# A change to a kernel

A Trainium2 kernel in raw Bass. Each change is traced through the code before it is run; then its result is given, and at the end why.

## The inputs

From the reference program:

~~~python
D_MODEL = 1024
BATCH = 1
SEQ = 512
DEPTH = 2
EPS = 1e-6
MLA_HEADS = 4
MLA_NOPE = 128
MLA_ROPE = 64
MLA_V = 128
MLA_Q_RANK = 384
MLA_KV_RANK = 256
MLA_ROPE_BASE = 10000.0
Q_BLOCK = 128
GLA_HEADS = 4
GLA_DK = 32
GLA_DV = 64
GLA_GATE_RANK = 16
GLA_GATE_NORM = 16.0
GLA_CHUNK = 64
RET_HEADS = 4
RET_DK = 32
RET_DV = 64
RET_CHUNK = 64
RET_ROPE_BASE = 10000.0
D_MIX = MLA_HEADS * MLA_V + GLA_HEADS * GLA_DV + RET_HEADS * RET_DV
IN_SIZES = (MLA_Q_RANK, MLA_KV_RANK, MLA_ROPE,
            GLA_HEADS * GLA_DK, GLA_HEADS * GLA_DK, GLA_HEADS * GLA_DV, GLA_GATE_RANK, GLA_HEADS * GLA_DV,
            RET_HEADS * RET_DK, RET_HEADS * RET_DK, RET_HEADS * RET_DV, RET_HEADS * RET_DV)
D_IN = sum(IN_SIZES)
D_FF = 2816
CONV_W = 3
DEPTH_2 = 1
HEAD_DIM = 64
BRANCH_WIDTH = D_MODEL // 2
A_GROUPS = ((128, 1), (512, 4), (2048, 16))
A_HEADS = BRANCH_WIDTH // HEAD_DIM
B_HEADS = BRANCH_WIDTH // HEAD_DIM
B_KV_HEADS = B_HEADS // 4
M_HEADS = 4
N_MEM = 256
def setup_inputs(seed=0):
    out = dict(first_inputs(seed))
    for name, value in second_inputs(seed + 1).items():
        if name != "x":
            out[name + "_2"] = value
    return out
def setup_inputs(seed=0):
    import zlib
    import numpy as np
    out = dict(_drawn_inputs(seed))
    spreads = {}
    factors = {'mla_q_norm': 3.836,
     'gla_b_gate': 8.0,
     'gla_out_norm': 7.28,
     'ret_out_norm': 7.267,
     'ffn_norm': 2.8,
     'ffn_conv_b': 3.773,
     'q_norm_2': 8.0,
     'k_norm_2': 8.0,
     'g_mem_2': 4.842}
    for name, (base, spread) in spreads.items():
        noise = np.random.default_rng([zlib.crc32(name.encode()), seed]).standard_normal(out[name].shape)
        drawn = base * np.exp(spread * noise) if base else spread * noise
        out[name] = __import__('jax').numpy.asarray(drawn.astype(out[name].dtype))
    for name, factor in factors.items():
        out[name] = (out[name] * factor).astype(out[name].dtype)
    return out
~~~

## The kernel

This version passes the check below. Parts that the changes do not touch are left out, as marked.

~~~python
import math
from collections import defaultdict
from contextlib import ExitStack
from functools import partial
import numpy as np
import concourse.bass as bass
from concourse import mybir
F32 = mybir.dt.float32
F32R = mybir.dt.float32r
BF16 = mybir.dt.bfloat16
U8 = mybir.dt.uint8
ALU = mybir.AluOpType
# ... lines 13 to 18 left out
KD = D // P
# ... lines 20 to 49 left out
CREDIT = {"w_split": 2, "tile_done": 1, "x_down": 1, "sq_sum": KD}
def constants():
# ... lines 52 to 61 left out
    sel = [np.zeros((P, P), f) for _ in range(2)]
# ... lines 63 to 104 left out
def build(nc, A, out, PER):
    ctx = ExitStack()
    sems = {}
    def sem(name):
        if name not in sems:
            sems[name] = ctx.enter_context(nc.semaphore(name))
        return sems[name]
    with ctx:
        def sb(name, shape, dt=F32):
            return ctx.enter_context(nc.sbuf_tensor(name, shape, dt))
        x_t = sb("x_t", [P, KD, S])
        w_raw = sb("w_raw", [P, 2, 2048])
        w_hi, w_lo = sb("w_hi", [P, 2, 2048], F32R), sb("w_lo", [P, 2, 2048], F32R)
# ... lines 118 to 181 left out
        gt_hi, gt_lo = at("gt_hi", 0, [P, 4, S], F32R), at("gt_lo", 8, [P, 4, S], F32R)
# ... lines 183 to 214 left out
        fulls2 = [at("full0", 90, [P, S])[:], at("full1", 94, [P, S])[:]]
# ... lines 216 to 221 left out
        def upto(eng, name, k=None):
            k = count[name] if k is None else k
            return layer[eng] * PER.get(name, 0) + CREDIT.get(name, 0) + k
        def tick(name, by=1):
            count[name] += by
            return by
# ... lines 228 to 231 left out
        def wsrc(name, l, c0, n, k0=0, k=None):
# ... lines 233 to 255 left out
        def two(name, c0, n=256, k0=0, k=None):
            return (k or A[name].shape[1] // P, [(0, wsrc(name, 0, c0, n, k0, k))])
        def second_chunks():
            out = []
            for hp in range(4):
                for gi in range(A_GROUPS):
                    c0 = (gi * A_HEADS + 2 * hp) * HD
                    out.append((KD, [(0, wsrc("w_in_2", 0, AQ + c0, P)), (P, wsrc("w_in_2", 0, AK + c0, P))]))
                if hp == 0:
# ... lines 265 to 267 left out
            def merge(br, b):
                for m in range(4):
                    out.append(two("w_in_2", MG + b * D + m * 256))
                    out.append(two(br, m * 256))
            out.extend(two("w_in_2", BQ + i * 256) for i in range(3))
            gate(GA)
            merge("w_br_a_2", 0)
# ... lines 275 to 277 left out
            merge("w_br_b_2", 1)
            gate(GM)
            merge("w_br_m_2", 2)
            out.extend(two("w_out_2", i * 256) for i in range(4))
            return out
        second = second_chunks()
        C2_V = 3
        C2_QK = 6
        C2_BQ = C2_QK + 12
        C2_GA = C2_BQ + 3
        C2_MA = C2_GA + 2
        C2_GB = C2_MA + 8
        C2_MQ = C2_GB + 2
        C2_KV = C2_MQ + 2
        C2_MB = C2_KV + 4
        C2_GM = C2_MB + 8
        C2_MM = C2_GM + 2
        C2_OUT = C2_MM + 8
        assert len(second) == C2_OUT + 4
        bank2 = [0 if C2_QK + 3 <= t // 2 < C2_GA else
                 (0, 3)[t % 2] if C2_GA <= t // 2 < C2_MQ or C2_MB <= t // 2 < C2_MM else t % 4
                 for t in range(2 * len(second))]
# ... lines 300 to 307 left out
        def mla_groups():
            groups = []
            for t in range(NT):
                insts = []
                for h in range(HEADS):
                    L, lo = (t + 1) * P, 64 * (h % 2)
                    q0 = t * P
                    score = [(0, L, qn[:, h, q0:q0 + P], kn[:, h, 0:L], True, False),
                             (0, L, qr[lo:lo + 64, h // 2, q0:q0 + P], kr[lo:lo + 64, 0:L], False, True)]
# ... lines 317 to 324 left out
        def a_pairs():
            pairs = []
            for hp in range(A_HEADS // 2):
                buf = qk[:, hp % 2]
                for r in range(RES):
                    own = slice(r * P, r * P + P)
                    score = [(0, S, lambda lo, b=buf, o=own: (b[lo:lo + 64, 0, o], b[lo:lo + 64, 1, :]))]
                    for gi in (1, 2):
                        score.append((S + (gi - 1) * P, P,
                                      lambda lo, b=buf, o=own, g=gi: (b[lo:lo + 64, 2 * g, o], b[lo:lo + 64, 2 * g + 1, o])))
                    pv = []
                    for e in range(2):
                        vcol = lambda gi: slice((gi * A_HEADS + 2 * hp + e) * HD, (gi * A_HEADS + 2 * hp + e + 1) * HD)
# ... lines 338 to 340 left out
        def b_pairs():
            pairs = []
            for hp in range(B_HEADS // 2):
                j = hp // 2
                for r in range(RES):
                    score = [(0, S, lambda lo, hp=hp, j=j, r=r: (q_b[lo:lo + 64, hp, r * P:r * P + P], k_b[lo:lo + 64, j, :]))]
# ... lines 347 to 351 left out
        def m_groups():
            groups = []
            for r in range(RES):
                insts = []
                for h in range(M_HEADS):
                    score = [(0, N_MEM, q_m[:, h, r * P:r * P + P], km[:, h, :], True, True)]
                    insts.append(Inst(N_MEM, score, None, [vm[:, c, h * P:h * P + P] for c in range(2)], h * P, P))
                groups.append((insts, o_br[:, r, :].rearrange("p (h d) -> p h d", h=M_HEADS)))
            return groups
# ... lines 361 to 372 left out
        def att_pe(pe, groups, probs, probs_t, fill={}, early={}, roped={}):
            base, obase = att_base["pe"], att_base["pe_o"]
            insts = [i for g_, _ in groups for i in g_]
# ... lines 376 to 393 left out
            def values(i):
# ... lines 395 to 398 left out
                for k, v in enumerate(it.pv):
# ... lines 400 to 405 left out
            for i in range(n):
# ... lines 407 to 413 left out
                if i in fill:
                    fill[i]()
# ... lines 416 to 418 left out
        def att_act(act, groups, pr, pt, fill={}):
            base = att_base["act"]
            insts = [i for g_, _ in groups for i in g_]
# ... lines 422 to 427 left out
            for i, it in enumerate(insts):
# ... lines 429 to 433 left out
                if i:
                    copy(i - 1)
                    if i - 1 in fill:
                        fill[i - 1]()
            copy(len(insts) - 1)
            if len(insts) - 1 in fill:
                fill[len(insts) - 1]()
            att_base["act"] += len(insts)
        def att_dve(dve, groups, fill={}, early={}):
            base, vbase = att_base["dve"], att_base["dve_pv"]
            insts = [i for g_, _ in groups for i in g_]
            banks = score_banks(insts)
            size = len(groups[0][0])
            def norm(q):
                dve.wait_ge(sem("pv"), upto(dve, "pv", vbase + (q + 1) * size))
                c = 16 + (q * size) % 16
                r = stats[:, 32:32 + size]
                dve.reciprocal(r, stats[:, c:c + size]).then_inc(sem("rinv"), tick("rinv"))
                dve.wait_ge(sem("rinv"), upto(dve, "rinv"))
                it = groups[q][0][0]
                src = ps[:, O_BANK, it.o_col:it.o_col + size * it.o_width].rearrange("p (h d) -> p h d", h=size)
                dve.tensor_tensor(groups[q][1], src, r.unsqueeze(2).to_broadcast([P, size, it.o_width]),
                                            ALU.mult).then_inc(sem("o_norm"), tick("o_norm"))
                dve.wait_ge(sem("o_norm"), upto(dve, "o_norm"))
            for i, it in enumerate(insts):
                dve.wait_ge(sem("score"), upto(dve, "score", base + i + 1))
                if it.mask is not None:
                    c0, table = it.mask
                    n = table.shape[-1]
                    part = wide_ps(banks[i % len(banks)], c0 + n)[:, c0:c0 + n]
                    dve.tensor_tensor(part, part, table, ALU.add).then_inc(sem("masked"), tick("masked"))
                    dve.wait_ge(sem("masked"), upto(dve, "masked"))
                if i - 2 in early:
                    early[i - 2]()
                c = i % 16
                dve.tensor_reduce(stats[:, c:c + 1], wide_ps(banks[i % len(banks)], it.width), AX.X, ALU.max,
                                            negate=True).then_inc(sem("nmax"), tick("nmax"))
                dve.wait_ge(sem("nmax"), upto(dve, "nmax"))
                if i - 2 in fill:
                    fill[i - 2]()
                if i % size == 1 and i > 1:
                    norm(i // size - 1)
            norm(len(groups) - 1)
            for i in (len(insts) - 2, len(insts) - 1):
                if i in fill:
                    fill[i]()
            att_base["dve"] += len(insts)
            att_base["dve_pv"] += len(insts)
        def pair_pe(pe, pairs, bank, ring, probs, probs_t, inv, fill={}, early=None, roped={}):
# ... lines 483 to 523 left out
            def slot(k):
                for f in fill.get(k, ()):
# ... lines 526 to 542 left out
        def pair_act(act, pairs, bank, pr, pt, norm, fill={}):
# ... lines 544 to 562 left out
            def slot(k):
                for f in fill.get(k, ()):
# ... lines 565 to 580 left out
        def pair_dve(dve, pairs, bank, inv, norm, fill={}):
            base, hbase = att_base["dve"], att_base["dve_pair"]
            def reduce(p, e):
                i, n = base + 2 * p + e, pairs[p].width
                c = (2 * p + e) % 16
                part = wide_ps(bank(p, e), n)
                dve.wait_ge(sem("score"), upto(dve, "score", i + 1))
                if pairs[p].mask is not None:
                    dve.tensor_tensor(part, part, pairs[p].mask, ALU.add).then_inc(sem("masked"), tick("masked"))
                    dve.wait_ge(sem("masked"), upto(dve, "masked"))
                dve.tensor_reduce(stats[:, c:c + 1], part, AX.X, ALU.max, negate=True).then_inc(sem("nmax"), tick("nmax"))
# ... lines 592 to 606 left out
            def slot(k):
                for f in fill.get(k, ()):
# ... lines 609 to 628 left out
        def norm_sq(act, tiles, buf):
            for k, t in enumerate(tiles):
                act.activation(buf[k], t, ACT.Square).then_inc(sem("sq"), tick("sq"))
                act.wait_ge(sem("sq"), upto(act, "sq"))
        def norm_stat(pe, first, tiles, bank, weights=None):
            for i, t in enumerate(tiles):
                pe.wait_ge(sem("sq"), upto(pe, "sq", first + i + 1))
                n = t.shape[-1]
                ins = pe.matmul(ps[:, bank, 0:n], weights if weights is not None else ones[:, :], t,
                                start=(i == 0), stop=(i == len(tiles) - 1))
            ins.then_inc(sem("stat"), tick("stat"))
        def sum_stat(pe, k):
            pe.wait_ge(sem("sq_sum"), upto(pe, "sq_sum", k))
            pe.matmul(ps[:, STAT_BANK, :], ones[:, :], rms_a[:], start=True, stop=True).then_inc(sem("stat"), tick("stat"))
        def norm_factor(act, first, bank, dim, dst):
            act.wait_ge(sem("stat"), upto(act, "stat", first + 1))
            n = dst.shape[-1]
            act.activation(dst, ps[:, bank, 0:n], ACT.Ln, bias=eps[:, 0:1], scale=1.0 / dim).then_inc(sem("log_ms"), tick("log_ms"))
            act.wait_ge(sem("log_ms"), upto(act, "log_ms"))
            act.activation(dst, dst, ACT.Exp, scale=-0.5).then_inc(sem("rms"), tick("rms"))
            act.wait_ge(sem("rms"), upto(act, "rms"))
        def parts_act(act, first, hi, fulls, start=0):
            for k, t in enumerate(hi, start):
# ... lines 652 to 658 stand in the diff
                dve.tensor_tensor(lo[k], fulls[k % 2], hi[k].bitcast(F32), ALU.subtract).then_inc(sem("h_lo"), tick("h_lo"))
                dve.wait_ge(sem("h_lo"), upto(dve, "h_lo"))
            for k in range(n):
# ... lines 662 to 667 stand in the diff
                if k == 0:
                    dve.wait_ge(sem("rms"), upto(dve, "rms", stat_no + 1))
                dve.scalar_tensor_tensor(dst, tiles[k], gain[:, k:k + 1], factor, ALU.mult, ALU.mult).then_inc(sem("h_full"), tick("h_full"))
                dve.wait_ge(sem("h_full"), upto(dve, "h_full"))
            return full
        def product(pe, dst, lhs, rhs, order, first=True, last=True, ready=None):
            for j, k in enumerate(order):
                (lh, ll), (rh, rl) = lhs(k), rhs(k)
                if ready is not None:
                    pe.wait_ge(sem("h_lo"), upto(pe, "h_lo", ready + j + 1))
                pe.matmul(dst, lh, rh, start=first and j == 0, stop=False)
                pe.matmul(dst, lh, rl, start=False, stop=False)
                ins = pe.matmul(dst, ll, rh, start=False, stop=last and j == len(order) - 1)
            return ins
        def features(pe, slot, half, K, hi, lo, bank, cols=P, n=S, k0=0, first=True, last=True, ready=None, order=None):
            wh, wl = slot_view(w_hi, slot, K), slot_view(w_lo, slot, K)
            c = slice(half * P, half * P + cols)
            return product(pe, ps[0:cols, bank, 0:n], lambda k: (wh[:, k, c], wl[:, k, c]),
                           lambda k: (hi[:, k0 + k, :], lo[:, k0 + k, :]), order or range(K), first, last, ready)
        def two_tiles(pe, slot, K, hi, lo, banks, widths, ready, order=None, before={}, turn=None):
            wh, wl = slot_view(w_hi, slot, K), slot_view(w_lo, slot, K)
            order = order or range(K)
            for j, k in enumerate(order):
# ... lines 691 to 693 left out
                for half in range(2):
                    c, dst = slice(half * P, half * P + widths[half]), ps[0:widths[half], banks[half], :]
                    last = j == len(order) - 1
                    pe.matmul(dst, wh[:, k, c], hi[:, k, :], start=j == 0, stop=False)
                    pe.matmul(dst, wh[:, k, c], lo[:, k, :], start=False, stop=False)
                    ins = pe.matmul(dst, wl[:, k, c], hi[:, k, :], start=False, stop=last)
                    if last:
                        ins.then_inc(sem("tile_done"), tick("tile_done"))
        def tokens(pe, slot, half, K, hi, lo, bank, tiles=(0, 1), c0=0, n=256, ready=None):
            wh, wl = slot_view(w_hi, slot, K), slot_view(w_lo, slot, K)
            for j, t in enumerate(tiles):
                ins = product(pe, ps[:, bank, j * n:j * n + n],
                              lambda k: (hi[:, k, t * P:t * P + P], lo[:, k, t * P:t * P + P]),
# ... lines 707 to 709 left out
        SLOT_A = [(0, 0, 1, 2, 2, 3, 4, 4, 5, 6, 6, 7), range(8, 20), range(20, 32),
                  (32, 33, 34, 35, 36, 37, 39, 40, 42, 43, 45, 46)]
        UNITS_B = [(k, part) for k in range(4, 16) for part in ((0, 1) if k % 4 < 2 else (None,))]
        SLOTS_B = sorted([3 * p + 1 for p in range(PAIRS - 1)] + [3 * p + 2 for p in (3, 7, 11)])
        SLOT_B = dict(zip(SLOTS_B, UNITS_B))
        def slots(*pairs_):
            out = defaultdict(list)
            for k, f in pairs_:
                out[k].append(f)
            return out
        FILL_M = {k: k for k in range(16)}
# ... lines 721 to 728 left out
        x1 = [qk[:, j // 6, j % 6] for j in range(KD)]
        fulls3 = [qk[:, 1, 2], qk[:, 1, 3]]
        heads16 = lambda t, d: t.rearrange("p t (h d) -> p (t h) d", d=d)
        SPLIT_K = [K for K, _ in layer_chunks(0)] + [KD, KD]
# ... lines 733 to 738 left out
        def _(sp):
# ... lines 740 to 748 left out
            def load(c, slot, parts, K):
                sp.wait_ge(sem("w_split"), upto(sp, "w_split", c - 1))
                for c0, src in parts:
                    n = src.shape[-1]
                    sp.dma_start(slot_view(w_raw, slot, K)[:, :, c0:c0 + n], src).then_inc(sem(f"w_loaded{slot}"), 16)
            with sp.Fori(0, DEPTH) as l:
                layer[sp] = l
                for c, (K, parts) in enumerate(layer_chunks(l)):
# ... lines 757 to 760 left out
                with sp.Fori(0, KF // 2) as i:
                    for s in range(2):
                        f = 2 * i + s
                        sp.wait_ge(sem("w_split"), upto(sp, "w_split", C_UP + f - 1))
                        for half in range(2):
                            src = A["ffn_w_up"][bass.ds(l, 1), :, bass.ds(f * P + half * FF, P)]
                            sp.dma_start(slot_view(w_raw, s, KD)[:, :, half * P:half * P + P],
                                         src.rearrange("a (k p) n -> p (a k) n", p=P)).then_inc(sem(f"w_loaded{s}"), 16)
                with sp.Fori(0, 2) as i:
                    for j in range(6):
                        m, kg = 2 * i + j // 3, j % 3
                        sp.wait_ge(sem("w_split"), upto(sp, "w_split", C_DOWN + 6 * i + j - 1))
                        K = DOWN_K[kg]
                        for k0 in (0, K // 2):
                            src = A["ffn_w_down"][bass.ds(l, 1), (8 * kg + k0) * P:(8 * kg + k0 + K // 2) * P, bass.ds(m * 256, 256)]
                            sp.dma_start(slot_view(w_raw, j % 2, K)[:, k0:k0 + K // 2, :],
# ... lines 777 to 779 left out
            def swap_halves(hp, j, t):
                n = 6 * hp + j
# ... lines 782 to 786 left out
                for b in range(4):
                    sp.dma_start(swapped[32 * b:32 * b + 32, (n + 2) % 4], qk[32 * (b ^ 1):32 * (b ^ 1) + 32, hp % 2, j]).then_inc(
                        sem(f"swapped{n % 4}"), 16)
            for c, (K, parts) in enumerate(second):
# ... lines 791 to 795 left out
                if c == C2_MA:
# ... lines 797 to 802 left out
                for hp in range(4):
                    first = C2_QK + 3 * hp if hp else 0
                    if first <= c - 2 < first + 3:
                        for j in (2 * (c - 2 - first), 2 * (c - 2 - first) + 1):
                            swap_halves(hp, j, 2 * first + j)
# ... lines 808 to 814 left out
        def _(pool):
            pool.memset(slot_view(w_raw, 0, KD)[:, :, P + ROPE + GATE_RANK:256], 0.0).then_inc(sem("w_split"), 1)
            pool.memset(ones[:], 1.0).then_inc(sem("w_split"), 1)
            pool.wait_ge(sem("w_split"), 2)
# ... lines 819 to 827 left out
            def split(c, slot, K):
                n = K * 256
                pool.wait_ge(sem("w_high"), upto(pool, "w_high", c + 1))
                pool.tensor_tensor(w_lo[:, slot, 0:n], w_raw[:, slot, 0:n], w_hi[:, slot, 0:n].bitcast(F32),
                                   ALU.subtract).then_inc(sem("w_split"), 1)
            layer[pool] = 0
            for c in range(2):
                split(c, c, KD)
            with pool.Fori(0, DEPTH) as l:
                layer[pool] = l
                for c in range(2, C_UP + 2):
                    if c == 2:
                        pool.wait_ge(sem("w_split"), upto(pool, "w_split", 2))
                    split(c, c % 2, SPLIT_K[c])
                    if c == C_OUT + 1:
                        pool.wait_ge(sem("ymla_rms"), upto(pool, "ymla_rms", 1))
                        ym = heads16(y_mla[:], VDIM)
                        pool.tensor_tensor(ym, ym, stats[:, 96:112].unsqueeze(2).to_broadcast([P, 16, VDIM]),
# ... lines 846 to 864 stand in the diff
                pe.wait_ge(sem("w_split"), upto(pe, "w_split", c + 1))
            def bank_free(t):
                if not isinstance(t, int) or t > 3:
                    pe.wait_ge(sem("tile_copied"), upto(pe, "tile_copied", t - 3))
            def tile(t, K, hi, lo, kind="f", width=P, **kw):
                c, half = t // 2, t % 2
                if half == 0:
                    split_ready(c)
                bank_free(t)
                if kind == "f":
                    ins = features(pe, c % 2, half, K, hi, lo, t % 4, width, **kw)
                else:
                    ins = tokens(pe, c % 2, half, K, hi, lo, t % 4, (2 * half, 2 * half + 1))
                ins.then_inc(sem("tile_done"), tick("tile_done"))
            pe.wait_ge(sem("init_i"), 16)
            pe.wait_ge(sem("init_x"), 16 * NT)
            pe.wait_ge(sem("w_split"), 2)
# ... lines 882 to 891 left out
            with pe.Fori(0, DEPTH) as l:
# ... lines 893 to 978 left out
                def ret_pairs(first):
                    if first == 0:
# ... lines 981 to 983 left out
                    pairs(lin[:, 2], lin[:, 3], RET_BANKS[first:first + 2], (first, first + 1))
# ... lines 985 to 1009 left out
                att_pe(pe, mla_groups(), prob, prob_t, fill={0: ret_halves, 2: partial(ret_pairs, 0), 4: partial(ret_pairs, 2), 7: ret_turn,
                                                            9: ret_update, 11: partial(ret_out, 0), 12: partial(ret_out, 1), 13: partial(turn_y, 0), 14: partial(turn_y, 1)})
# ... lines 1012 to 1027 left out
                with pe.Fori(0, 2) as i:
                    for q in range(2):
                        for part, K in enumerate(DOWN_K):
                            j = 3 * q + part
                            split_ready(C_DOWN + 6 * i + j)
                            pe.wait_ge(sem("hid_lo"), upto(pe, "hid_lo", 8 * part + K))
                            for half in range(2):
                                if part == 0:
                                    pe.wait_ge(sem("tile_copied"), upto(pe, "tile_copied", T_DOWN + 4 * i + 2 * q + half - 3))
                                features(pe, j % 2, half, K, hid_hi, hid_lo, 2 * q + half, k0=8 * part,
                                             first=part == 0, last=part == 2).then_inc(sem("tile_done"), tick("tile_done"))
# ... lines 1039 to 1044 left out
            def tile2(t, kind="f", K=KD, hi=h_hi, lo=h_lo, n=S, ready=None, part=None):
                c, half = t // 2, t % 2
                b = bank2[t]
                if part == 1:
                    features(pe, c % 2, half, K, hi, lo, b, first=False,
# ... lines 1050 to 1055 left out
                if part == 0:
                    features(pe, c % 2, half, K, hi, lo, b, last=False, order=range(K // 2))
                    return
                if kind == "f":
                    ins = features(pe, c % 2, half, K, hi, lo, b, n=n, ready=ready)
                elif kind == "t":
                    ins = tokens(pe, c % 2, half, K, hi, lo, b, (2 * half, 2 * half + 1), ready=ready)
                else:
                    ins = tokens(pe, c % 2, half, K, hi, lo, b, (half,))
# ... lines 1065 to 1068 left out
            def turn_branch(first):
# ... lines 1070 to 1073 left out
            def merge_tile(c0, k, first, part=None):
                if k % 4 == 2:
                    pe.wait_ge(sem("h_lo"), upto(pe, "h_lo", first + 4))
                if k % 4 < 2:
                    tile2(2 * c0 + k, part=part)
                else:
                    tile2(2 * c0 + k, K=4, hi=gt_hi, lo=gt_lo)
# ... lines 1081 to 1088 left out
            def next_tile(hp, j, part):
                t = 2 * (C2_QK + 3 * hp + 3) + j
                tile2(t, part=part)
            pair_pe(pe, a_pairs(), A_BANKS, 1, prob2, prob2_t, inv_a,
                    fill=slots(*[(SLOT_A[hp][2 * j + part], partial(next_tile, hp, j, part))
                                 for hp in range(4) for j in range(6) for part in range(2)]),
                    early=values_copied, roped={RES * hp: 6 * hp + 6 for hp in range(4)})
# ... lines 1096 to 1115 left out
            merge_tile(C2_MA, 0, 8)
# ... lines 1117 to 1120 left out
            merge_tile(C2_MA, 1, 8)
# ... lines 1122 to 1125 left out
            merge_tile(C2_MA, 2, 8)
            turn_b(4)
            merge_tile(C2_MA, 3, 8)
# ... lines 1129 to 1134 left out
            pair_pe(pe, b_pairs(), B_BANKS, 2, prob_b, prob_bt, inv_b,
                    fill=slots(*[(i, partial(merge_tile, C2_MA, k, 8, part)) for i, (k, part) in SLOT_B.items()]))
# ... lines 1137 to 1149 left out
            chunk2(C2_MQ)
            chunk2(C2_MQ + 1)
            pe.wait_ge(sem("h_lo"), upto(pe, "h_lo", 20))
            for j in range(4):
                chunk2(C2_KV + j, "f" if j < 2 else "m", hi=mem_hi, lo=mem_lo, n=N_MEM)
            pe.wait_ge(sem("tile_copied"), upto(pe, "tile_copied", 2 * C2_MB))
            pe.wait_ge(sem("h_lo"), upto(pe, "h_lo", 24))
            att_pe(pe, m_groups(), prob2, prob2_t,
                   fill={i: partial(merge_tile, C2_MB, k, 20) for i, k in FILL_M.items()})
# ... lines 1159 to 1162 left out
            for k in range(16):
                merge_tile(C2_MM, k, 24)
            split_ready(C2_OUT)
            for t in (2 * C2_OUT, 2 * C2_OUT + 1):
                pe.wait_ge(sem("tile_copied"), upto(pe, "tile_copied", before2[t] + 1))
            two_tiles(pe, C2_OUT % 2, KD, h_hi, h_lo, [bank2[2 * C2_OUT + i] for i in range(2)], (P, P), 28)
            for t in range(2 * C2_OUT + 2, 2 * C2_OUT + KD):
# ... lines 1170 to 1181 left out
        def _(act):
# ... lines 1183 to 1189 left out
            def high(c, slot, K, loaded):
                n = K * 256
                act.wait_ge(sem(f"w_loaded{slot}"), upto(act, f"w_loaded{slot}", 16 * loaded))
                act.activation(w_hi[:, slot, 0:n], w_raw[:, slot, 0:n], ACT.Copy).then_inc(sem("w_high"), 1)
            act.preload_act_table_set("natural_log_exp_and_others")
            for k in range(KD):
                act.wait_ge(sem("init_turn"), k + 1)
                act.activation(x_t[:, k], ps[:, MAIN + k % 4, :], ACT.Copy).then_inc(sem("init_xt"), 1)
# ... lines 1198 to 1200 left out
            for slot in range(2):
                act.wait_ge(sem(f"w_loaded{slot}"), 32)
                act.activation(w_hi[:, slot], w_raw[:, slot], ACT.Copy).then_inc(sem("w_high"), 1)
            dmas = [n_dma[0::2], n_dma[1::2]]
            Ks = [K for K, _ in layer_chunks(0)]
            def next_high(c):
                high(c + 2, c % 2, Ks[c + 2] if c + 2 < C_UP else KD, sum(dmas[c % 2][:c // 2 + 2]))
            with act.Fori(0, DEPTH) as l:
# ... lines 1209 to 1239 left out
                for t, d in enumerate(z_dst):
# ... lines 1241 to 1283 left out
                for j, d in enumerate([qn[:, h] for h in range(4)] + [qr[:, i] for i in range(2)]):
# ... lines 1285 to 1290 left out
                for j, d in enumerate([kn[:, h] for h in range(4)] +
# ... lines 1292 to 1303 left out
                att_act(act, mla_groups(), prob, prob_t, fill={
                    3: partial(lin_gate, LIN["ret"]["gate"], sig_r), 7: partial(lin_turned, 1, kd_t_r, 0),
                    11: partial(lin_copy, 1, o_sb_r, (0, 3), (0,)), 12: partial(lin_copy, 1, o_sb_r, (0, 3), (1,)),
                    13: partial(high_y, 0), 14: partial(high_y, 1)})
# ... lines 1308 to 1325 left out
                for k in range(KD):
                    act.wait_ge(sem("x_mix"), upto(act, "x_mix", k + 1))
                    act.activation(h_hi[:, k], x_t[:, k], ACT.Copy, scale=col(G_FFN + k, 1)).then_inc(sem("h_hi"), tick("h_hi"))
# ... lines 1329 to 1374 left out
            for k in range(KD):
                act.wait_ge(sem("x1_full"), upto(act, "x1_full", k + 1))
                act.activation(sq_2[:, k], x1[k], ACT.Square).then_inc(sem("sq"), tick("sq"))
# ... lines 1378 to 1380 left out
            def copy2(tile, dst, **kw):
                copy_tile(tile, bank2[tile], dst, **kw)
                c = tile // 2 + 2
                if tile % 2 and c < len(second):
                    slot, n = c % 2, second[c][0] * 128
                    loaded = sum(len(p_) for _, p_ in second[slot:c + 1:2])
                    act.wait_ge(sem(f"w_loaded{slot}"), upto(act, f"w_loaded{slot}", 16 * loaded))
                    for q in range(2):
                        act.activation(w_hi[:, slot, q * n:q * n + n], w_raw[:, slot, q * n:q * n + n],
                                       ACT.Copy).then_inc(sem("w_high"), 1)
# ... lines 1391 to 1398 left out
            def branch_parts(first):
                parts_act(act, first, [gt_hi[:, k] for k in range(4)], fulls2)
            def copy_qk(hp, j):
                copy2(2 * (C2_QK + 3 * hp if hp else 0) + j, qk[:, hp % 2, j], scale=HD ** -0.5 if j % 2 == 0 else 1.0)
            def copy_b(j):
                copy2(2 * C2_BQ + j, q_b[:, j] if j < 5 else v_feat[:])
            act.wait_ge(sem("x1"), upto(act, "x1", KD))
# ... lines 1406 to 1410 left out
            pair_act(act, a_pairs(), A_BANKS, prob2, prob2_t, norm_a,
                     fill=slots(*[(SLOT_A[hp][2 * j + 1], partial(copy_qk, hp + 1, j) if hp < 3 else partial(copy_b, j))
                                  for hp in range(4) for j in range(6)]))
# ... lines 1414 to 1421 left out
            parts_act(act, 8, [gt_hi[:, k] for k in (0, 1)], fulls2)
            copy2(2 * C2_GA + 2, sgates[0][:, 2], func=ACT.Silu)
            parts_act(act, 8, [gt_hi[:, 2]], fulls2, 2)
            copy2(2 * C2_GA + 3, sgates[0][:, 3], func=ACT.Silu)
            act.preload_act_table_set("natural_log_exp_and_others")
            parts_act(act, 8, [gt_hi[:, 3]], fulls2, 3)
# ... lines 1428 to 1432 left out
            for k in range(4):
                merge_copy(0, C2_MA, k)
            pair_act(act, b_pairs(), B_BANKS, prob_b, prob_bt, norm_bt,
                     fill=slots(*[(i, partial(merge_copy, 0, C2_MA, k)) for i, (k, part) in SLOT_B.items() if part != 0]))
# ... lines 1437 to 1452 left out
            parts_act(act, 12, [mem_hi[:, k] for k in range(KD)], [f[:, 0:N_MEM] for f in fulls2])
            for j in range(2):
                copy2(2 * C2_MQ + j, q_m[:, j], scale=P ** -0.5)
            branch_parts(20)
            for j in range(2, 4):
                copy2(2 * C2_MQ + j, q_m[:, j], scale=P ** -0.5)
            for j in range(4):
                copy2(2 * C2_KV + j, km[:, j], n=N_MEM)
            for j in range(4):
                copy2(2 * C2_KV + 4 + j, vm[:, j % 2, j // 2 * 256:j // 2 * 256 + 256], n=256)
            act.preload_act_table_set("exp_and_others")
            att_act(act, m_groups(), prob2, prob2_t, fill={i: partial(merge_copy, 1, C2_MB, k) for i, k in FILL_M.items()})
# ... lines 1465 to 1473 left out
            for k in range(16):
                merge_copy(2, C2_MM, k)
# ... lines 1476 to 1481 left out
            for k in range(KD):
                t = 2 * C2_OUT + k
# ... lines 1484 to 1495 left out
        def _(dve):
            dve.memset(eps[:], EPS).then_inc(sem("g_scaled"), 1)
            dve.wait_ge(sem("g_scaled"), 1)
            def add_square(x, scratch, first):
                if first:
# ... lines 1501 to 1506 left out
            for k in range(KD):
                dve.wait_ge(sem("init_xt"), k + 1)
                if k == 0:
                    dve.tensor_tensor(rms_a[:], x_t[:, k], x_t[:, k], ALU.mult).then_inc(sem("sq_sum"), 1)
                else:
                    dve.tensor_tensor(sq_in[:], x_t[:, k], x_t[:, k], ALU.mult).then_inc(sem("init_sq"), 1)
# ... lines 1513 to 1531 left out
            def split_low(c, slot, K):
                n = K * 256
                dve.wait_ge(sem("w_high"), upto(dve, "w_high", c + 1))
                dve.wait_ge(sem("w_split"), upto(dve, "w_split", c))
                dve.tensor_tensor(w_lo[:, slot, 0:n], w_raw[:, slot, 0:n], w_hi[:, slot, 0:n].bitcast(F32),
                                  ALU.subtract).then_inc(sem("w_split"), 1)
            with dve.Fori(0, DEPTH) as l:
# ... lines 1539 to 1544 left out
                hi, lo = [h_hi[:, k] for k in range(KD)], [h_lo[:, k] for k in range(KD)]
                xs = [x_t[:, k] for k in range(KD)]
                parts_dve(dve, 0, normed(dve, xs, col(G_ATTN, 8), rms_a[:], 0), hi, lo, fulls1)
# ... lines 1548 to 1558 left out
                dve.tensor_tensor(gl[:, 3], gl[:, 3], gl[:, 2], ALU.subtract).then_inc(sem("gate_log"), tick("gate_log"))
# ... lines 1560 to 1563 left out
                dve.tensor_tensor(by_tile(gl[:, 6]), b4[:, :, P - 1:P].to_broadcast([P, NT, P]), b4,
                                  ALU.subtract).then_inc(sem("decay_rest"), tick("decay_rest"))
                dve.wait_ge(sem("decay_rest"), upto(dve, "decay_rest"))
                def diff(i):
                    n = LEVELS[i]
                    v = gl[:, 0].rearrange("p (b n) -> p b n", n=2 * n)
                    dve.tensor_tensor(gl[:, 1].rearrange("p (b n) -> p b n", n=2 * n), v,
                                      v[:, :, n - 1:n].to_broadcast([P, S // (2 * n), 2 * n]),
                                      ALU.subtract).then_inc(sem("lvl_diff"), tick("lvl_diff"))
# ... lines 1573 to 1631 left out
                parts_dve(dve, PART["q"], normed(dve, [cq[:, k] for k in range(3)], col(G_Q, 3), rms_a[:], 1),
# ... lines 1633 to 1635 left out
                parts_dve(dve, PART["kv"], normed(dve, [cq[:, 3 + k] for k in range(2)], col(G_KV, 2), rms_b[:], 2),
                          hi[3:5], lo[3:5], fulls1)
# ... lines 1638 to 1645 left out
                def ret_decayed():
                    for j, (src, dec) in enumerate(((lin[:, 2], ret_q), (lin[:, 3], ret_k))):
# ... lines 1648 to 1650 left out
                def ret_weights(first):
                    dve.wait_ge(sem("lvl_a"), upto(dve, "lvl_a", 9 + first // 2))
                    for h in (first, first + 1):
# ... lines 1654 to 1664 left out
                def low(k, src, gain):
                    dve.scalar_tensor_tensor(lo[k], src, gain, hi[k].bitcast(F32), ALU.mult,
                                             ALU.subtract).then_inc(sem("h_lo"), tick("h_lo"))
# ... lines 1668 to 1671 left out
                att_dve(dve, mla_groups(), fill={
                    0: ret_rope, 1: ret_decayed, 2: partial(ret_weights, 0),
                    3: partial(lin_silu, 1, LIN["ret"]["gate"], sig_r),
                    4: lambda: (ret_weights(2), mla_squares(0)), 8: partial(mla_squares, 1),
                    9: partial(lin_update, 1, um_r, (3, 7), lambda t: ret_c),
                    12: partial(mla_squares, 2), 13: lambda: (lin_squares(1, o_sb_r, um_r), low_y(0), low_y(1))})
# ... lines 1678 to 1681 left out
                for m in range(KD):
                    dve.wait_ge(sem("tile_copied"), upto(dve, "tile_copied", 2 * C_OUT + m + 1))
                    dve.tensor_tensor(x_t[:, m], x_t[:, m], tmp[:, m % 2], ALU.add).then_inc(sem("x_mix"), tick("x_mix"))
                    dve.wait_ge(sem("x_mix"), upto(dve, "x_mix"))
                    add_square(x_t[:, m], tmp[:, m % 2], m == 0)
                for k in range(KD):
                    dve.wait_ge(sem("h_hi"), upto(dve, "h_hi", PART["ffn"] + k + 1))
                    low(k, x_t[:, k], col(G_FFN + k, 1))
                dve.memset(a_pad[:, :, 0:2], 0.0).then_inc(sem("pad"), tick("pad"))
                with dve.Fori(0, KF // 2) as i:
                    for s in range(2):
# ... lines 1693 to 1714 left out
                        dve.tensor_tensor(hid_lo[:, bass.ds(f, 1), :].rearrange("p a n -> p (a n)"), b_sb[:],
                                                       hid_hi[:, bass.ds(f, 1), :].rearrange("p a n -> p (a n)").bitcast(F32),
                                                       ALU.subtract).then_inc(sem("hid_lo"), 1)
# ... lines 1718 to 1721 left out
                with dve.Fori(0, 2) as i:
                    for q in range(2):
                        for part in range(2):
                            split_low(C_DOWN + 6 * i + 3 * q + part + 2, (3 * q + part) % 2, DOWN_K[(part + 2) % 3])
                        for half in range(2):
# ... lines 1727 to 1729 left out
                            x_m = x_t[:, bass.ds(4 * i + j, 1), :].rearrange("p a n -> p (a n)")
# ... lines 1731 to 1735 left out
                                dve.wait_ge(sem("sq_reset"), upto(dve, "sq_reset", 1))
                            dve.tensor_tensor(rms_a[:], rms_a[:], src, ALU.add).then_inc(sem("sq_sum"), 1)
                            dve.wait_ge(sem("sq_sum"), upto(dve, "sq_sum", KD + 4 * i + j + 1))
                        split_low(C_DOWN + 6 * i + 3 * q + 4, (3 * q + 2) % 2, DOWN_K[1])
                count["x_down"] = KD
                count["sq_tile"], count["sq_sum"] = 2 * KD - 1, 2 * KD
            end_layer("dve")
            layer[dve] = 2
            att_base.update(dve=0, dve_pv=0)
            by_class = lambda t: t.rearrange("p (n r) -> p r n", r=RES)
            for k in range(KD):
                if k == 0:
                    dve.wait_ge(sem("rms"), upto(dve, "rms", 1))
                dve.scalar_tensor_tensor(x1[k].rearrange("p (r n) -> p r n", r=RES), by_class(x_t[:, k]),
# ... lines 1750 to 1755 stand in the diff
                    if b < 2:
                        src = o_br[:, k, :]
                    else:
                        dve.wait_ge(sem("o_turned"), upto(dve, "o_turned", k + 1))
# ... lines 1760 to 1766 stand in the diff
                dst = merged[:, n]
                term = dst if b == 0 else tmp2[:]
                ins = dve.scalar_tensor_tensor(term, gate_br[:, half], 1.0, y_br[:, half], ALU.add, ALU.mult)
                if b:
                    ins.then_inc(sem("merge_term"), tick("merge_term"))
                    dve.wait_ge(sem("merge_term"), upto(dve, "merge_term"))
# ... lines 1773 to 1778 stand in the diff
            def rope_qk(hp, j):
                z, n = qk[:, hp % 2, j], 6 * hp + j
                dve.wait_ge(sem("tile_copied"), upto(dve, "tile_copied", 2 * (C2_QK + 3 * hp if hp else 0) + j + 1))
                dve.wait_ge(sem(f"swapped{n % 4}"), 64 * (n // 4 + 1))
                dve.tensor_tensor(tmp2[:], swapped[:, (n + 2) % 4], a_sin[:], ALU.mult).then_inc(sem("rope_sin"), tick("rope_sin"))
                dve.wait_ge(sem("rope_sin"), upto(dve, "rope_sin"))
                dve.tensor_tensor(z, z, a_cos[:], ALU.mult).then_inc(sem("rope_cos"), tick("rope_cos"))
                dve.wait_ge(sem("rope_cos"), upto(dve, "rope_cos"))
                dve.tensor_tensor(z, z, tmp2[:], ALU.add).then_inc(sem("roped"), tick("roped"))
# ... lines 1788 to 1795 stand in the diff
            def norm_b(j):
                dve.wait_ge(sem("rms"), upto(dve, "rms", 2 + j + 1))
                z = q_b[:, j]
                dve.scalar_tensor_tensor(z, z, g2[:, 56 + j // 4:57 + j // 4], rms_a[:], ALU.mult,
                                         ALU.mult).then_inc(sem("h_norm"), tick("h_norm"))
                dve.wait_ge(sem("h_norm"), upto(dve, "h_norm"))
            def rope_b(j):
                rope(j, q_b[:, j], ps[:, 6 + j % 2, :], ax_cos, ax_sin, q_b[:, j], tmp2[:])
            norm_b(0)
            norm_b(1)
            rope_b(0)
            rope_b(1)
            norm_b(2)
            norm_b(3)
            norm_b(4)
            rope_b(2)
            rope_b(3)
            rope_b(4)
            dve.wait_ge(sem("k_spread"), upto(dve, "k_spread", 1))
# ... lines 1815 to 1842 stand in the diff
            dve.wait_ge(sem("rms"), upto(dve, "rms", 9))
            dve.wait_ge(sem("x1"), upto(dve, "x1", KD))
            for r in range(RES):
                c = slice(r * P, r * P + P)
                dve.tensor_tensor(out_t[:, :, c], out_t[:, :, c], rms_a[:, c].unsqueeze(1).to_broadcast([P, KD, P]),
                                  ALU.mult).then_inc(sem("out_scaled"), tick("out_scaled"))
                dve.wait_ge(sem("out_scaled"), upto(dve, "out_scaled"))
                dve.tensor_tensor(out_t[:, :, c], out_t[:, :, c], x_t[:, :, c], ALU.add).then_inc(sem("out_full"), tick("out_full"))
                dve.wait_ge(sem("out_full"), upto(dve, "out_full"))
            end_layer("dve")
        return total
PER_LAYER = {
    "tab_loaded": 16, "ymla": 1, "stat": 4, "tile_done": 2 * CH_LAYER, "gate": 1, "lvl_a": 10, "kd_turned": 2,
    "u_sum": 2, "o_lin": 4, "rot": 5, "score": 16, "pt_done": 16, "pv": 16, "y_turned": 8, "log_ms": 4, "rms": 4,
    "h_hi": 29, "tile_copied": TILES_LAYER, "gk": 1, "gate_abs": 1, "gate_exp": 1, "gate_ln": 1, "decay_exp": 2,
# ... lines 1858 to 1864 left out
    "conv": KF, "silu_scaled": KF, "hid_lo": KF, "sq_reset": 1, "x_down": 8, "w_split": CH_LAYER,
    "w_high": CH_LAYER, "w_loaded0": 16 * 49, "w_loaded1": 16 * 51,
# ... lines 1867 to 1871 left out
def kernel(**inputs):
# ... lines 1873 to 1879 left out
    aps = {n: nc.dram_tensor(f"in_{n}_dram", a.shape, _mybir.dt.from_np(a.dtype), kind="ExternalInput").ap()
           for n, a in arrays.items()}
    out = nc.dram_tensor("out_0_dram", (1, S, D), _mybir.dt.float32, kind="ExternalOutput").ap()
    build(nc, aps, out, PER_LAYER)
    r = _run(nc, [{f"in_{n}_dram": a for n, a in arrays.items()}], core_ids=[0])
    return r.results[0]["out_0_dram"]
~~~

## The check

Each version is built for the chip and then run in the instruction-level simulator with its race detector on. The run must end, and the outputs must be finite and agree with the reference within bounds. A version can fail by a data race, a semaphore race, a deadlock, NaN or inf, wrong values, a read of memory that it has not written, or a refusal by the build. The simulator fills memory that was never written with NaN and refuses most reads of bytes that still belong to an earlier tile.

## Change 1, to the kernel above

~~~diff
--- before.py
+++ after.py
@@ -652,7 +652,7 @@
                 act.wait_ge(sem("h_full"), upto(act, "h_full", first + k + 1))
                 act.activation(t, fulls[k % 2], ACT.Copy).then_inc(sem("h_hi"), tick("h_hi"))
                 act.wait_ge(sem("h_hi"), upto(act, "h_hi"))
-        def parts_dve(dve, first, full, hi, lo, fulls):
+        def parts_dve(dve, first, full, hi, lo, fulls, after={}):
             n = len(lo)
             def low(k):
                 dve.wait_ge(sem("h_hi"), upto(dve, "h_hi", first + k + 1))
@@ -662,6 +662,8 @@
                 full(k, fulls[k % 2])
                 if k:
                     low(k - 1)
+                if k in after:
+                    after[k]()
             low(n - 1)
         def normed(dve, tiles, gain, factor, stat_no):
             def full(k, dst):
@@ -846,19 +848,9 @@
                                            ALU.mult).then_inc(sem("ymla"), tick("ymla"))
                         pool.wait_ge(sem("ymla"), upto(pool, "ymla"))
             layer[pool] = 2
-            pool.wait_ge(sem("w_split"), upto(pool, "w_split", 2))
-            for c, (K, _) in enumerate(second):
-                if c > 1:
-                    slot, n = c % 2, K * 128
-                    for q in range(2):
-                        pool.wait_ge(sem("w_high"), upto(pool, "w_high", 2 * c - 1 + q))
-                        ins = pool.tensor_tensor(w_lo[:, slot, q * n:q * n + n], w_raw[:, slot, q * n:q * n + n],
-                                                 w_hi[:, slot, q * n:q * n + n].bitcast(F32), ALU.subtract)
-                    ins.then_inc(sem("w_split"), 1)
-                if c == 1:
-                    for k in range(KD):
-                        pool.wait_ge(sem("x1_full"), upto(pool, "x1_full", k + 1))
-                        pool.tensor_copy(x_t[:, k], x1[k]).then_inc(sem("x1"), tick("x1"))
+            for k in range(KD):
+                pool.wait_ge(sem("x1_full"), upto(pool, "x1_full", k + 1))
+                pool.tensor_copy(x_t[:, k], x1[k]).then_inc(sem("x1"), tick("x1"))
         @block.tensor
         def _(pe):
             def split_ready(c):
@@ -1750,6 +1742,14 @@
                                                    g2[:, k:k + 1], by_class(rms_a[:]), ALU.mult, ALU.mult).then_inc(sem("x1_full"), tick("x1_full"))
                 dve.wait_ge(sem("x1_full"), upto(dve, "x1_full"))
             parts_dve(dve, 0, normed(dve, x1, g2[:, 8:16], rms_a[:], 1), hi, lo, fulls3)
+            def split2(c):
+                slot, n = c % 2, second[c][0] * 128
+                dve.wait_ge(sem("w_split"), upto(dve, "w_split", c))
+                for q in range(2):
+                    dve.wait_ge(sem("w_high"), upto(dve, "w_high", 2 * c - 1 + q))
+                    ins = dve.tensor_tensor(w_lo[:, slot, q * n:q * n + n], w_raw[:, slot, q * n:q * n + n],
+                                            w_hi[:, slot, q * n:q * n + n].bitcast(F32), ALU.subtract)
+                ins.then_inc(sem("w_split"), 1)
             def branch_parts(b, c0, first):
                 def gated(k, dst):
                     dve.wait_ge(sem("tile_copied"), upto(dve, "tile_copied", 2 * c0 + k + 1))
@@ -1760,7 +1760,10 @@
                         src = ps[:, 4 + k, :]
                     dve.tensor_tensor(dst, src, sgates[b][:, k], ALU.mult).then_inc(sem("h_full"), tick("h_full"))
                     dve.wait_ge(sem("h_full"), upto(dve, "h_full"))
-                parts_dve(dve, first, gated, [gt_hi[:, k] for k in range(4)], [gt_lo[:, k] for k in range(4)], fulls2)
+                parts_dve(dve, first, gated, [gt_hi[:, k] for k in range(4)], [gt_lo[:, k] for k in range(4)], fulls2,
+                          after={1: partial(split2, c0 + 2)} if b != 1 else {})
+                if b != 1:
+                    split2(c0 + 3)
             def merge(b, c0, k):
                 half, n = k % 2, 2 * (k // 4) + k % 2
                 dve.wait_ge(sem("tile_copied"), upto(dve, "tile_copied", 2 * c0 + k + 1))
@@ -1773,6 +1776,7 @@
                     ins = dve.tensor_tensor(dst, dst, tmp2[:], ALU.add)
                 ins.then_inc(sem("merged"), tick("merged"))
                 dve.wait_ge(sem("merged"), upto(dve, "merged"))
+            split2(2)
             dve.wait_ge(sem("win_loaded"), 48)
             dve.tensor_copy(win[:], win_in[:]).then_inc(sem("win_cast"), 1)
             dve.wait_ge(sem("win_cast"), 1)
@@ -1788,8 +1792,14 @@
                 dve.wait_ge(sem("roped"), upto(dve, "roped"))
             for j in range(6):
                 rope_qk(0, j)
+                if j == 1 or j == 3:
+                    split2(3 + j // 2)
+            for c in range(5, C2_QK + 3 + 2):
+                split2(c)
             pair_dve(dve, a_pairs(), A_BANKS, inv_a, norm_a,
-                     fill=slots(*[(SLOT_A[hp][2 * j + 1] + 2, partial(rope_qk, hp + 1, j)) for hp in range(3) for j in range(6)]))
+                     fill=slots(*[(SLOT_A[hp][2 * j + 1] + 2, partial(rope_qk, hp + 1, j)) for hp in range(3) for j in range(6)],
+                                *[(SLOT_A[hp][2 * j + 1] + 1, partial(split2, C2_QK + 3 * hp + 3 + j // 2 + 2))
+                                  for hp in range(4) for j in (1, 3, 5)]))
             branch_parts(0, C2_GA, 8)
             dve.wait_ge(sem("late_loaded"), 16)
             ax_cos, ax_sin = late[:, 3 * P:3 * P + S], late[:, 3 * P + S:3 * P + 2 * S]
@@ -1815,28 +1825,48 @@
             for j in range(2):
                 dve.tensor_copy(k_b[:, j], ps[:, 4 + j, :]).then_inc(sem("k_b"), tick("k_b"))
                 dve.wait_ge(sem("k_b"), upto(dve, "k_b"))
+            split2(C2_MA + 2)
             for k in (2, 3):
                 merge(0, C2_MA, k)
+            split2(C2_MA + 3)
             pair_dve(dve, b_pairs(), B_BANKS, inv_b, norm_bt,
-                     fill=slots(*[(i, partial(merge, 0, C2_MA, k)) for i, (k, part) in SLOT_B.items() if k % 4 > 1]))
+                     fill=slots(*[(i, partial(merge, 0, C2_MA, k)) for i, (k, part) in SLOT_B.items() if k % 4 > 1],
+                                *[(i, partial(split2, C2_MA + k // 2 + 2)) for i, (k, part) in SLOT_B.items() if k % 2 and part != 0]))
+            split2(C2_MQ)
+            split2(C2_MQ + 1)
             parts_dve(dve, 12, normed(dve, [mem_t[:, k] for k in range(KD)], g2[:, 16:24], rms_a[:, 0:N_MEM], 7),
                       [mem_hi[:, k] for k in range(KD)], [mem_lo[:, k] for k in range(KD)], [f[:, 0:N_MEM] for f in fulls2])
+            split2(C2_KV)
             branch_parts(1, C2_GB, 20)
-            att_dve(dve, m_groups(), fill={i: partial(merge, 1, C2_MB, k) for i, k in FILL_M.items() if k % 4 > 1})
+            for c in range(C2_KV + 1, C2_MB + 2):
+                split2(c)
+            def merge_m(k):
+                if k % 4 > 1:
+                    merge(1, C2_MB, k)
+                if k % 2:
+                    split2(C2_MB + k // 2 + 2)
+            att_dve(dve, m_groups(), fill={i: partial(merge_m, k) for i, k in FILL_M.items()})
             branch_parts(2, C2_GM, 24)
             def merged_low(k):
                 dve.wait_ge(sem("h_hi"), upto(dve, "h_hi", 28 + k + 1))
                 dve.tensor_tensor(h_lo[:, k], merged[:, k], h_hi[:, k].bitcast(F32), ALU.subtract).then_inc(sem("h_lo"), tick("h_lo"))
                 dve.wait_ge(sem("h_lo"), upto(dve, "h_lo"))
-            for k in (2, 3, 6, 7, 10, 11):
-                merge(2, C2_MM, k)
+            for k in range(12):
+                if k % 4 > 1:
+                    merge(2, C2_MM, k)
+                if k % 2:
+                    split2(C2_MM + k // 2 + 2)
+            split2(C2_OUT)
             for m in range(KD - 2):
                 merged_low(m)
             for k in (14, 15):
                 merge(2, C2_MM, k)
+            split2(C2_OUT + 1)
             for m in range(KD - 2, KD):
                 merged_low(m)
             for k in range(1, KD):
+                if k in (2, 4):
+                    split2(C2_OUT + 1 + k // 2)
                 dve.wait_ge(sem("sq"), upto(dve, "sq", 21 + k + 1))
                 dve.tensor_tensor(rms_a[:], sq_2[:, 0] if k == 1 else rms_a[:], sq_2[:, k], ALU.add).then_inc(sem("sq_sum"), tick("sq_sum"))
                 dve.wait_ge(sem("sq_sum"), upto(dve, "sq_sum"))
~~~

### Trace

1. The hunks in diff order:
   - `parts_dve` gains `after`, run after `low(k - 1)`.
   - Pool loses its wait on `w_split` and the split loop of the second program. It keeps the `x1` copies qk → `x_t`.
   - `split2(c)` on DVE waits on `w_split` and `w_high`, writes `w_lo` in two halves and increments `w_split` once.
   - `branch_parts` calls `split2(c0 + 2)` after k=1 and `split2(c0 + 3)` at the end, for b≠1.
   - `split2(2)` follows the first `parts_dve`. Chunks 3 and 4 go between ropes, 5 to 10 before `pair_dve`, and more in the A fills.
   - Further splits go around and in the B fills, around the memory parts, in `merge_m`, in the last merge loop and in the final sum.

2. Chunk numbers. C2_QK=6, BQ=18, GA=21, MA=23, GB=31, MQ=33, KV=35, MB=39, GM=47, MM=49, OUT=57; there are 61 chunks. Is every chunk from 2 to 60 split once and in order?
   - Prelude: 2, 3, 4, then `range(5, 11)` gives 5..10.
   - A fills give 11+3hp+j//2: 11, 12, 13 up to 20, 21, 22.
   - GA gives 23, 24; then 25 and 26.
   - B fills, odd k=5..15: 27..32. Then 33, 34, 35.
   - `range(36, 41)`: 36..40. `merge_m`, odd k=1..15: 41..48. GM: 49, 50.
   - k=1..11: 51..56. Then 57, 58, and 59 and 60 at k=2 and 4.

   No gap and no repeat.

3. Semaphore values. `w_high` for chunks 0 and 1 rises once each and later twice each, so chunk 2 ends its halves at 3 and 4. `2 * c - 1 + q` gives 3 and 4; for c=60 it gives 119 and 120. `upto` with `layer[dve] = 2` adds two layers, and `w_split` also adds credit 2. Before `split2(c)`, c splits are done: the wait passes. The last `split_low` index is C_DOWN+13, which covers chunks 0 and 1 of the second program, so `split2(2)` finds its count.

4. Can `w_split` be met by two incrementers? Pool no longer increments it here, and every increment after chunk 1 comes from DVE in program order. One increment covers two halves. Does the first half finish before it? The Trainium skill, PSUM page, states that the VectorE queue is strict FIFO, and the increment sits on the later engine instruction. The halves are disjoint and neither reads the other's result.

5. Removed Pool wait: does an `x_t` write lose protection? `x1_full` k+1 follows DVE's read of `x_t[:, k]`, and Pool still waits on it. Printed ACT reads of `x_t` for `h_hi` precede DVE's `low`, hence `x1_full`. Both users, `act.wait_ge(sem("x1")...)` and the final DVE wait, remain.

6. Overwriting `w_lo`. Chunk c shares its slot with c-2. `copy2` issues `w_high` for c after copying the last tile of c-2, so PE has finished reading. SP reloads `w_raw` after `w_split` reaches c-1, that is after the split of c-2. The order that Pool relied on now reaches DVE by the same increments.

7. Prelude cycle? `split2(2)` needs tile 1 copied, whose inputs are complete after the first `parts_dve`. `split2(3)` follows rope j=1 and needs chunk 1's copy; load 3 needs `w_split` 2. `split2(4)` needs chunk 2, already split. The swaps for j=4, 5 come at SP c=4, behind load 4, which needs `w_split` 3, that is `split2(2)`. Chunks 5..10 each need the copy of c-2, split two steps earlier; the last needs tile 17, chunk 8. It flows.

8. A fills. hp=0: ACT copies j=1, 3, 5 at slots 2, 4, 7; the splits stand at DVE slots 3, 5, 8. Can a DVE slot wait for ACT one slot earlier? The B code already had `merge` at DVE slot i wait for `merge_copy` at ACT slot i, with i=13 (3p+1) and i=11 (3p+2). DVE 3p+3 waiting on ACT 3p+2 is a later position with the same wait, so it is weaker.
   - PE needs chunk 11 at slot 5; its split is at 3. Chunk 14: PE 16, split 12. Chunk 20: PE 42, split 36.
   - Load 13 waits for `w_split` 12, met at slot 3. Rope n=10 at slot 8 needs that and earlier ropes.
   - Swaps before load 14 are n=10, 11. Their ring of four needs roped 7 and 8, done by slot 4, before the split at 12.

9. The last A split is at slot 47. Does `pair_dve` call slot 47? The loop is left out. With three slots per pair and 16 pairs the range would be 0..47, which `SLOTS_B` (3p+1, 3p+2) fits, but no printed line proves it.

10. GA. `split2(23)` sits after k=1, before `gated(2)`. ACT raises `w_high` in the copy of GA+1, ahead of its copy of GA+2 that `gated(2)` awaits anyway. `split2(24)` needs the copy of GA+3, which `gated(3)` has awaited; load 24 needs `w_split` 23, from chunk 22. ACT passes this before serving the later norms. GM has the same tile order, for 49 and 50.

11. B. 25 and 26 precede the pair. Chunk 27: split at slot 10, used by PE at 16. Chunk 30: split at 28, used at 40. In slot 13 `merge(0, C2_MA, 7)` runs first, then `split2(28)`, both fed by the same ACT copy. 33 and 34 need the GB copies, which must lie before the printed `parts_act(act, 12, ...)`; MQ copies follow that.

12. Memory part. `split2(35)` comes after the memory parts; ACT copies MQ 0 and 1 then, before `branch_parts(20)`. 36 needs MQ+3 after those parts; 37..40 need KV chunks 35..38, each already split when PE reaches it.

13. `merge_m`. Fill k runs in DVE iteration k+2 after nmax. `split2(41)` runs at i=3; PE needs it at fill 4. For even k PE needs the split of DVE iteration k-1, which asks only score k-1 and ACT fill k-3. The last two fills run after the final `norm` and give 47..48 without loss.

14. End. `split2(57)` needs MM tile 13: chunk 55, split at k=9; `merge` 11 is done. 59 at k=2 needs OUT+1, and 60 at k=4 needs OUT+3, whose square DVE awaited at k=3. PE reaches chunks 59 and 60 later.

15. Legality: `split_low` already issues this DVE subtract with the same dtypes and buffers; no PSUM is touched. `split2` is defined before each call.

16. No fault is found. The riskiest access is `split2(22)` at slot 47, unseen in its loop; next is DVE waiting on ACT inside the pairs, closed by the same-slot merges in B. A deadlock would be the failure if either failed. The forecast is a pass.

Verdict before the run: it passes the check (chance of passing: 83 in 100).

### Result

The version passed the check. It also gave the right result on a Trainium2 chip.

## Why change 1 passed

A near version deadlocked:

~~~text
DeadlockException: Deadlock detected!
simulate(): machine quiescent with 9 timeline(s) still parked — deadlock:
  Core 0: ACT waits for DVE, DVE waits for ACT.
  The program has branches, so an instruction said to be still to come may never run.
  Core 0: ACT is stuck at I-9813 (Activation, kernel.py:653): h_full (Sem179) is 46 and must be >= 47. DVE I-12318 (TensorTensor, kernel.py:1761) would add 1, but comes 2 instructions after I-12314, where DVE is stuck; 7 more instructions would add to it.
[cut]
~~~

From that version to this one:

~~~diff
--- before.py
+++ after.py
@@ -1838,7 +1838,6 @@
                       [mem_hi[:, k] for k in range(KD)], [mem_lo[:, k] for k in range(KD)], [f[:, 0:N_MEM] for f in fulls2])
             split2(C2_KV)
-            split2(C2_KV + 1)
             branch_parts(1, C2_GB, 20)
-            for c in range(C2_KV + 2, C2_MB + 2):
+            for c in range(C2_KV + 1, C2_MB + 2):
                 split2(c)
             def merge_m(k):
~~~

The tightest place is in DVE's memory part, where `split2(C2_KV)` stands just before `branch_parts(1, C2_GB, 20)` and chunk 36 only after it. `split2(36)` waits for `w_high`. ACT raises that count in `copy2` of an odd tile, for chunk `tile // 2 + 2`. Chunk 35 comes from tile 67 (`2 * C2_MQ + 1`), which ACT copies before its `branch_parts(20)`. Chunk 36 comes from tile 69, which ACT copies after it. ACT's `branch_parts(20)` waits for the `h_full` increments that DVE's `branch_parts(1, ...)` makes.

`for c in range(C2_KV + 1, C2_MB + 2)` therefore keeps 36 to 40 behind the gated products. The near version called `split2(C2_KV + 1)` first. Its message has ACT at `h_full` 46, needing 47, and the DVE TensorTensor in `gated` two instructions behind I-12314, where DVE is stuck. I-12314 is likely the first subtract of `split2(36)`; the message as printed does not show its wait.

The rule comes from the code: each engine runs its stream in order, so a DVE wait must not precede work on which ACT's increment depends. Every chunk from 2 to 60 is still split once, in order, by DVE alone.

The trace in hindsight. The deciding step is 12: "36 needs MQ+3 after those parts". It places chunk 36 behind the exchange in which the near version locked, though it does not spell out the cycle, and step 16 ranks slot 47 above it.

Step 13 is false in "The last two fills run after the final `norm` and give 47..48": those fills are 14 and 15, and only 15 splits, giving 48. Chunk 47 comes from fill 13, inside the loop at i=15.

Step 9 rested on left-out lines; the pass settles that slot 47 is served, since `split2(22)` has no other caller. Step 8's argument inside the pairs and step 10's "GM has the same tile order" also leaned on unprinted lines, and the pass bears them out.

To carry over. When work moves to another engine's in-order stream, find for each new wait the exact instruction that raises it, and check that the raising engine does not first wait on something the waiting engine issues later.
